# A change to a kernel

A Trainium2 kernel in raw Bass. Each change is traced through the code before it is run; then its result is given, and at the end why.

## The inputs

From the reference program:

~~~python
D_MODEL = 1024
BATCH = 1
SEQ = 1024
DEPTH = 1
DEC_BATCH = 8
DEC_SEQ = 4
PAST_LEN = 1024
PAGE_SIZE = 128
N_BRANCH = 4
BR_WIDTH = D_MODEL // 4
CHUNK = 128
A_GROUPS = 4
A_GDIM = BR_WIDTH // A_GROUPS
SC_WIDTH = 3
CF_WIDTH = 31
SB_HEADS = 4
SB_HDIM = BR_WIDTH // SB_HEADS
SB_BIAS_INIT = -6.0
Q_BLOCK = 128
D_FF = 2816
FFN_CONV = 3
PLE_DIM = 256
EPS = 1e-6
A_COLS = 2 * BR_WIDTH
B_COLS = 3 * BR_WIDTH
C_COLS = 2 * BR_WIDTH
D_COLS = 3 * BR_WIDTH
G_COLS = N_BRANCH * D_MODEL
IN_COLS = A_COLS + B_COLS + C_COLS + D_COLS + G_COLS
SPLITS = (A_COLS, A_COLS + B_COLS, A_COLS + B_COLS + C_COLS, A_COLS + B_COLS + C_COLS + D_COLS)
kernel_name = "hybrid_gated_branch_decoder_step"
~~~

The reference program's inputs, by name, type and shape:

~~~text
x_prompt: float32 [1, 1024, 1024]
x_sample: float32 [8, 4, 1024]
p_prompt: float32 [1, 1, 1024, 256]
p_sample: float32 [1, 8, 4, 256]
cache_k: float32 [1, 80, 128, 4, 64]
cache_v: float32 [1, 80, 128, 4, 64]
page_table: int32 [8, 8]
state_conv_b: float32 [1, 8, 2, 256]
state_conv_c: float32 [1, 8, 30, 256]
state_ffn_conv: float32 [1, 8, 2, 5632]
g_mix: float32 [1, 1024]
w_in: float32 [1, 1024, 6656]
ln_v_g: float32 [1, 256]
ln_v_b: float32 [1, 256]
w_sp: float32 [1, 4, 128, 128]
b_sp: float32 [1, 4, 128]
conv_b_w: float32 [1, 3, 256]
conv_c_w: float32 [1, 31, 256]
ln_c_g: float32 [1, 256]
ln_c_b: float32 [1, 256]
sb_bias: float32 [1, 4]
w_br: float32 [1, 4, 256, 1024]
w_o: float32 [1, 1024, 1024]
g_ffn: float32 [1, 1024]
w_up: float32 [1, 1024, 5632]
ffn_conv_w: float32 [1, 3, 5632]
w_down: float32 [1, 2816, 1024]
g_ple: float32 [1, 1024]
w_ple_gate: float32 [1, 1024, 1024]
w_ple: float32 [1, 256, 1024]
g_final: float32 [1024]
~~~

## The kernel

This version passes the check below. Parts that the changes do not touch are left out, as marked.

~~~python
from contextlib import ExitStack
import numpy as np
import concourse.bass as bass
from concourse import mybir
F32 = mybir.dt.float32
F32R = mybir.dt.float32r
I32 = mybir.dt.int32
ALU = mybir.AluOpType
ACT = mybir.ActivationFunctionType
P = 128
D_MODEL = 1024
KT = D_MODEL // P
TP = 1024
NB, TS = 8, 4
NS = NB * TS
T = TP + NS
CH = T // 3
NCH = 3
PC = TP - 2 * CH
W = 256
HEADS, HD = 4, 64
# ... lines 22 to 26 left out
N_PAGES, PAGE = 8, 128
N_PHYS = 80
EPS = 1e-6
N_MIX = 20
N_GATE = 32
QC = 512
NEG = -1.0e30
CW = 31
# ... lines 35 to 44 left out
def hybrid_layer(nc, d):
    units = units_of_prompt()
    NU = len(units)
    STEPS = NU + 1 + N_PAGES
    ctx = ExitStack()
    with ctx:
        def sem(name):
            return ctx.enter_context(nc.semaphore(name))
        base = 16512
        def at(name, shape, dt, offset):
            size = int(np.prod(shape[1:])) * 4
            assert offset % 32 == 0 and base + offset + size <= 229344, (name, offset, size)
            return nc.alloc_sbuf_tensor_at(name, shape, dt, offset=base + offset)
        w_raw = at("w_raw", [P, 2, 1280], F32, 0)
        w_hi = at("w_hi", [P, 2, 1280], F32R, 10240)
        w_lo = at("w_lo", [P, 2, 1280], F32R, 20480)
        h_hi = at("h_hi", [P, KT, T], F32R, 30720)
        h_lo = at("h_lo", [P, KT, T], F32R, 64512)
        C0 = 98304
# ... lines 64 to 70 left out
        M0 = C0 + 9088
        X = at("X", [P, KT, T], F32, M0)
        Q0 = M0 + 33792
# ... lines 74 to 77 left out
        one_col = small[:, 110:111]
        conv_b_w = small[:, 41:47]
        conv_c_w = small[:, 47:47 + 2 * CW]
        q = at("q", [P, 2, T], F32, M0)
# ... lines 82 to 87 stand in the diff
        spl = at("softplus", [P, 3, QC], F32, Q0 + 21504)
# ... lines 89 to 101 stand in the diff
        qbd = at("qbd", [P, 2, NB, 2, TS], F32, A0 + 3584)
# ... lines 103 to 121 stand in the diff
        acc = at("conv_sum", [P, LC - CW + 1], F32, Q0 + 27680)
        cv = at("cv", [P, 2, T], F32, Q0 + 8608)
        csq = at("csq", [P, 2, CH], F32, Q0 + 27680)
        cstd = at("cstd", [P, CH], F32, Q0 + 27680 + 2816)
        slots = at("slots", [P, 2, 2, 2, T], F32R, Q0 + 32896)
# ... lines 127 to 144 left out
        ps = ctx.enter_context(nc.psum_tensor("ps", [P, 8, 512], F32))
        w_in = [sem("w_in0"), sem("w_in1")]
        w_high = sem("w_high")
        w_split = sem("w_split")
# ... lines 149 to 153 left out
        a_full = sem("a_full")
        a_read = sem("a_read")
# ... lines 156 to 160 left out
        n_std = sem("n_std")
        n_t = sem("n_t")
        n_hi = sem("n_hi")
# ... lines 164 to 170 stand in the diff
        later_full, t_ready = sem("later_full"), sem("t_ready")
        a_ready, pv_done = sem("a_ready"), sem("pv_done")
        o_read = sem("o_read")
        kp_in = [sem(f"kp_in{g}") for g in range(2)]
        vp_in = sem("vp_in")
        states_in = sem("states_in")
# ... lines 177 to 183 left out
        va_stat, va_std, va_done = sem("va_stat"), sem("va_std"), sem("va_done")
        mix_full, mix_read = sem("mix_full"), sem("mix_read")
        tables_masked = sem("tables_masked")
        pads_ready = sem("pads_ready")
# ... lines 188 to 198 left out
        phases = [("w_mix", 0, N_MIX, 1024), ("w_gate", 0, N_GATE, 1280), ("w_o", 0, KT, 1024)]
# ... lines 200 to 204 left out
        first_tile = []
        n_tiles = 0
        for _, _, n, _ in phases:
# ... lines 208 to 211 left out
        for name, _, n, _ in phases:
# ... lines 213 to 219 left out
        def tokens(c):
            return slice(c * CH, (c + 1) * CH)
# ... lines 222 to 224 left out
        def sample_states(buf, pad):
            a = pad + TP
            return buf[:, a:a + NB * (pad + TS)].rearrange("p (b t) -> p b t", b=NB)[:, :, :pad]
# ... lines 228 to 246 left out
        def offset(i):
            _, qc, kb = units[i]
            return max(0, kb * P - qc * QC)
        def width(i):
            return slice(offset(i), QC) if i < NU else slice(0, P)
# ... lines 252 to 255 left out
        def is_last(i):
            return units[i][2] == 0 if i < NU else i == STEPS - 1
        def on_diagonal(i):
            return units[i][2] * P >= units[i][1] * QC if i < NU else i == NU
# ... lines 260 to 270 stand in the diff
            return sum(1 for j in range(min(i, STEPS)) if is_last(j))
        def pages(engine, g, cache, ring, landed):
            page = N_PAGES - 1 - g
            for b in range(NB):
                phys = engine.value_load(ptab[0:1, b * N_PAGES + page:b * N_PAGES + page + 1],
                                         min_val=0, max_val=N_PHYS - 1)
                src = d[cache][bass.ds(phys, 1)].rearrange("a p n -> p (a n)")
                engine.dma_start(ring[:, b, :], src).then_inc(landed, 16)
        block = ctx.enter_context(nc.Block())
        @block.sync
        def _(sp):
            def weights(ph, p0=0, p1=None):
                name, t0, n, cols = phases[ph]
                b = first_tile[ph]
                p1 = n // 2 if p1 is None else p1
# ... lines 286 to 289 left out
                with sp.Fori(p0, p1) as p:
                    for j in range(2):
                        sp.wait_ge(w_split, p * 2 + (b + j - 1))
                        one(p, j)
            sp.dma_start(X[:, :, tokens(0)], d["x"][0]).then_inc(x_in[0], 16)
            for name, dst in (("small", small), ("mean1024", mean1024), ("mean256", mean256),
                              ("ident", ident), ("ffn_w", ffn_w), ("ffn_state", ffn_state)):
                sp.dma_start(dst[:], d[name]).then_inc(consts_in, 16)
            for j in range(2):
                sp.dma_start(X[:, :, tokens(1 + j)], d["x"][1 + j]).then_inc(x_in[1 + j], 16)
                sp.dma_start(w_raw[:, j, 0:1024], d["w_mix"][j]).then_inc(w_in[j], 16)
            for name, dst in (("tri", tri), ("comp", comp), ("causal", causal), ("own", own),
# ... lines 302 to 334 stand in the diff
            sp.wait_ge(g_used, 3 * 24)
            for p in range(13, 16):
                weights(1, p, p + 1)
                for m in range(3 * (p - 13), min(KT, 3 * (p - 12))):
                    sp.dma_start(x_again[:, m, :].rearrange("p (c n) -> p c n", c=NCH),
                                 d["x"][:, :, m, :].rearrange("c p n -> p c n")).then_inc(x2_in, 16)
            for ph in range(2, PLE):
                weights(ph)
                if ph == UP[-1]:
                    sp.wait_ge(d_read, 3 * d_tiles(DOWN[-1]))
                    for t in range(2):
                        sp.dma_start(p_in[t][:], d["p"][:, t, :]).then_inc(p_land, 16)
            weights(PLE)
            for c in range(NCH):
                for h in range(2):
                    sp.wait_ge(n_t, 24 * 3 + 8 * c + 4 * h + 4)
                    t = slice(4 * h, 4 * h + 4)
                    sp.dma_start(d["y"][t, :, tokens(c)].rearrange("t p n -> p t n"),
                                 X[:, t, tokens(c)]).then_inc(out_y, 16)
            sp.wait_ge(out_y, 16 * 6)
        @block.gpsimd
        def _(pool):
            def lows(n, c):
                nt = norm_bufs[n][3]
                for t in range(KT):
                    if t in DVE_LOWS:
                        continue
                    i = 8 * (NCH * n + c) + t
# ... lines 363 to 379 stand in the diff
                            s, first = done_with[ph - 1]
                            pool.wait_ge(s, 3 * (first + phases[ph - 1][2] - 1 + j))
                        one(0, j)
                        if norm is not None:
# ... lines 384 to 386 left out
                s, first = done_with[ph]
                with pool.Fori(p0, p1) as p:
                    for j in range(2):
                        pool.wait_ge(s, p * 6 + 3 * (first + j - 1))
# ... lines 391 to 401 stand in the diff
                               ).then_inc(tables_masked, 1)
# ... lines 403 to 409 stand in the diff
        def _(pe):
            def product(j, blocks, rhs_hi, rhs_lo, out, full):
                last = 3 * len(blocks) - 1
                m = 0
                for i, b in enumerate(blocks):
                    wh = w_hi[:, j, b * P:(b + 1) * P]
                    wl = w_lo[:, j, b * P:(b + 1) * P]
                    for w_, r_ in ((wh, rhs_hi(i)), (wh, rhs_lo(i)), (wl, rhs_hi(i))):
                        mm = pe.matmul(out, w_, r_, start=(m == 0), stop=(m == last))
                        m += 1
                mm.then_inc(full, 1)
            def norm_sum(n, c):
                m = NCH * n + c
                pe.wait_ge(n_add, adds(n, 8 * c + 7 if n == 0 else 21 + c))
                if m >= 2:
# ... lines 425 to 431 stand in the diff
                            norm_sum(0, c1)
                    if c == 0:
                        pe.wait_ge(w_split, p * 2 + (b + j + 1))
                    if norm is not None:
                        for t in (6, 7):
                            pe.wait_ge(*lows_done(KT * (NCH * norm + c) + t))
                    if norm != 0:
# ... lines 439 to 446 stand in the diff
                        pe.wait_ge(d_read, dn * 3 + (c - 2))
                    if first is not None:
                        first(c)
                    product(j, blocks, lambda i: rhs_hi(i, c), lambda i: rhs_lo(i, c),
                            ps[:, 3 + c, 0:CH], d_full)
# ... lines 452 to 455 left out
            def transpose(src, n, bank):
                blk = n % 9
                w_ = P if blk < 8 else NS
                if n >= 2:
                    pe.wait_ge(tr_read, n - 1)
                for t in range(2):
                    mm = pe.transpose(ps[0:w_, bank, t * P:(t + 1) * P],
                                      src[:, t, blk * P:blk * P + w_], ident[:])
                mm.then_inc(tr_full, 1)
# ... lines 465 to 473 left out
            def scores(i):
                if i >= NU:
                    pe.wait_ge(z_read, i)
                elif i >= 2:
                    pe.wait_ge(z_read, i - 1)
                bank = z_bank(i)
                if i < NU:
# ... lines 481 to 484 left out
                    mm = pe.matmul(ps[:, bank, width(i)], k[r, h // 2, kc], q[r, h // 2, qs],
                                   start=True, stop=True)
                elif i == NU:
                    pe.wait_ge(qk_ready, 2)
                    for hp in range(2):
# ... lines 490 to 506 stand in the diff
                pe.wait_ge(sp_ready, i + 1)
                n = keys(i)
                if i < NU:
                    out = ps[:, chain_bank(i), width(i)]
                    pe.matmul(out, tri_r[:], spl_hi[:, i % 3, width(i)], start=is_first(i),
                              stop=False, skip_group_check=True)
                    pe.matmul(out, tri_r[:], spl_lo[:, i % 3, width(i)], start=False,
                              stop=is_last(i), skip_group_check=True).then_inc(later_full, 1)
                    return
                pe.matmul(ps[:, chain_bank(i), width(i)], tri[0:n, :], bufs(i)[2][0:n, width(i)],
                          start=is_first(i), stop=is_last(i), skip_group_check=True
                          ).then_inc(later_full, 1)
            def rest(i):
                pe.wait_ge(t_ready, i + 1)
                if i < NU and not is_last(i):
                    for part in (spl_hi, spl_lo):
                        pe.matmul(ps[:, chain_bank(i), width(i)], comp_r[:],
                                  part[:, i % 3, width(i)], start=False, stop=False,
                                  skip_group_check=True)
                elif not is_last(i):
                    n = keys(i)
                    pe.matmul(ps[:, chain_bank(i), width(i)], comp[0:n, :],
                              bufs(i)[2][0:n, width(i)], start=False, stop=False,
                              skip_group_check=True)
            def values(i):
                pe.wait_ge(a_ready, i + 1)
                if is_first(i) and chains_before(i):
                    pe.wait_ge(o_read, chains_before(i))
                if i < NU:
                    h, qc, kb = units[i]
                    r = HD * (h % 2)
                    mm = pe.matmul(ps[r:r + HD, 7, width(i)], vT[:, kb, h * HD:(h + 1) * HD],
                                   av[:, i % 3, width(i)], start=is_first(i), stop=is_last(i),
                                   skip_group_check=True)
# ... lines 541 to 578 stand in the diff
                    pe.wait_ge(tables_masked, 2)
                if m >= 2:
                    pe.wait_ge(mix_read, m - 1)
                if m < 4:
                    t, half = m // 2, m % 2
                    for c4 in range(4):
                        for g in range(2):
                            f = (2 * t + g) * 64
                            mm = pe.matmul(ps[64 * g:64 * g + 64, 4 + 2 * half,
# ... lines 588 to 590 left out
                else:
                    for t in range(2):
                        for g in range(2):
                            f = (2 * t + g) * 64
                            mm = pe.matmul(ps[64 * g:64 * g + 64, 4, t * NS:(t + 1) * NS],
# ... lines 596 to 611 stand in the diff
            pe.wait_ge(z_read, STEPS)
            def norm_of_c(m):
                if m >= 2 * NCH:
                    return
                c = m // 2
                if m % 2 == 0:
                    pe.wait_ge(c_conv, 2)
                    for t in range(2):
                        mm = pe.matmul(ps[:, 6, 0:CH], mean256[:], cv[:, t, tokens(c)],
                                       start=(t == 0), stop=(t == 1))
                    mm.then_inc(c_mean, 1)
                else:
                    pe.wait_ge(c_sq, c + 1)
                    for t in range(2):
                        mm = pe.matmul(ps[:, 7, 0:CH], mean256[:], csq[:, t, :],
# ... lines 627 to 716 left out
        def _(act):
# ... lines 718 to 735 left out
            def squares_and_norm(n, ph):
# ... lines 737 to 745 left out
                highs(n, 0)
                squares_of_tile(n, p, 1, d_read, count, (2,))
# ... lines 748 to 771 stand in the diff
                for t in range(KT):
                    i = KT * c + t
                    square(0, i, i % 3, X[:, t, tokens(c)])
            act.preload_act_table_set("sqrt_and_others")
# ... lines 776 to 788 left out
            def softplus_part(i):
                w, n = width(i), keys(i)
                z, out = bufs(i)[0][0:n, w], bufs(i)[1][0:n, w]
                act.wait_ge(z_read, i + 1)
                if i >= 2:
                    act.wait_ge(sp_high if i < NU else sp_ready, i - 1)
                act.activation(out, z, ACT.Abs).then_inc(lch, 1)
                act.wait_ge(lch, 2 * i + 1)
                act.activation(out, out, ACT.Exp, scale=-1.0).then_inc(lch, 1)
                act.wait_ge(lch, 2 * i + 2)
                act.activation(out, out, ACT.Ln, bias=one_col[0:n]).then_inc(l_ready, 1)
            def weights_of(i):
                w, n = width(i), keys(i)
                act.wait_ge(t_ready, i + 1)
                if i >= 3:
                    act.wait_ge(pv_done, i - 2)
                act.activation(bufs(i)[3][0:n, w], bufs(i)[0][0:n, w], ACT.Exp
                               ).then_inc(a_ready, 1)
            act.preload_act_table_set("natural_log_exp_and_others")
            for i in range(-2, NU + 2):
                if i >= 2:
# ... lines 810 to 843 stand in the diff
                act.wait_ge(prod_done, t + 1)
                act.dma_start(d["b_last"][t], last_cols(pb[:, t, :], 2)).then_inc(out_state, 16)
            for t in range(2):
                act.wait_ge(prod_done, t + 3)
                act.dma_start(d["c_last"][t], last_cols(pcv[:, t, :], CW - 1)
# ... lines 849 to 934 left out
        def _(dve):
            chain = [0]
            def link(ins):
                ins.then_inc(dch, 1)
                chain[0] = chain[0] + 1
                dve.wait_ge(dch, chain[0])
# ... lines 941 to 1026 left out
            for hp in range(2):
                dve.wait_ge(a_read, 3 * (hp + 1))
                for h2 in range(2):
                    r = slice(64 * h2, 64 * h2 + 64)
                    ins = dve.tensor_copy(qbd[r, hp, :, h2, :], as_samples(q[r, hp, TP:T]))
            ins.then_inc(qk_ready, 1)
# ... lines 1033 to 1040 stand in the diff
            def biased(i):
                w, n = width(i), keys(i)
                dve.wait_ge(z_full, i + 1)
                if 5 <= i < NU:
                    dve.wait_ge(a_ready, i - 4)
                elif i >= NU:
                    dve.wait_ge(a_ready, i - 3)
# ... lines 1048 to 1055 left out
            def exponent(i):
                w, n = width(i), keys(i)
                dve.wait_ge(later_full, i + 1)
                z = bufs(i)[0][0:n, w]
                bank = 3 + units[i][0] % 2 if i < NU else 3
                dve.wait_ge(z_read, i + 1)
                ins = dve.tensor_tensor(z, z, ps[0:n, bank, w], ALU.subtract)
                if on_diagonal(i):
                    link(ins)
                    m = bufs(i)[0][0:n, offset(i) if i < NU else 0:][:, 0:P]
                    ins = dve.tensor_tensor(m, m, (causal if i < NU else own)[0:n, 1, :], ALU.add)
                ins.then_inc(t_ready, 1)
            def softplus(i):
# ... lines 1069 to 1075 stand in the diff
                    dve.wait_ge(pv_done, i - 4)
                z, ln_part, out, _ = bufs(i)
                ins = dve.scalar_tensor_tensor(out=out[0:n, w], in0=z[0:n, w], scalar=0.0,
                                               in1=ln_part[0:n, w], op0=ALU.max, op1=ALU.add)
                if on_diagonal(i):
                    link(ins)
                    m = out[0:n, offset(i) if i < NU else 0:][:, 0:P]
                    ins = dve.tensor_tensor(m, m, (causal if i < NU else own)[0:n, 0, :], ALU.mult)
                if i < NU:
                    link(ins)
                    dve.tensor_copy(spl_hi[:, i % 3, w], spl[:, i % 3, w]).then_inc(sp_high, 1)
                else:
                    ins.then_inc(sp_ready, 1)
            def output(i):
                dve.wait_ge(pv_done, i + 1)
                if i < NU:
                    h, qc, _ = units[i]
                    r = slice(HD * (h % 2), HD * (h % 2) + HD)
                    dve.tensor_copy(q[r, h // 2, qc * QC:(qc + 1) * QC], ps[r, 7, :]
                                    ).then_inc(o_read, 1)
                else:
                    for hp in range(2):
                        for h2 in range(2):
                            r = slice(64 * h2, 64 * h2 + 64)
                            src = ps[r, 7, hp * 64:(hp + 1) * 64].rearrange(
                                "p (b h t) -> p b h t", b=NB, h=2)[:, :, h2, :]
                            ins = dve.tensor_copy(as_samples(q[r, hp, TP:T]), src)
                    ins.then_inc(o_read, 1)
# ... lines 1104 to 1113 left out
            def into_slot(s, src):
                link(dve.tensor_copy(slot_hi[:, s], src))
                dve.tensor_tensor(slot_lo[:, s], src, slot_hi[:, s], ALU.subtract
                                  ).then_inc(slot_ready, 1)
            def times_side(n, buf, pad, t):
                dve.wait_ge(a_read, 3 * (n + 1))
                dve.tensor_tensor(buf[:, pad:pad + TP], buf[:, pad:pad + TP], side[:, t, 0:TP],
                                  ALU.mult)
                dve.tensor_tensor(sample_cols(buf, pad), sample_cols(buf, pad),
                                  as_samples(side[:, t, TP:T]), ALU.mult).then_inc(prod_done, 1)
# ... lines 1124 to 1131 left out
            def mixed(m):
                dve.wait_ge(mix_full, m + 1)
                if m < 4:
# ... lines 1135 to 1142 left out
                    link(dve.tensor_tensor(u[:, t, part], u[:, t, part], va[:, t, part], ALU.mult))
                else:
                    dve.tensor_tensor(va[:, :, TP:T],
                                      ps[:, 4, 0:2 * NS].rearrange("p (t n) -> p t n", t=2),
# ... lines 1147 to 1194 stand in the diff
                m = bass.ds(p * 2 + j, 1)
                for c in range(NCH):
                    dve.wait_ge(a_read, p * 6 + ((a + j) * 3 + c + 1))
                    dve.wait_ge(d_full, p * 6 + ((dn + j) * 3 + c + 1))
                    g = gate[:, c, :]
                    dve.tensor_tensor(g, g, ps[:, 3 + c, 0:CH], ALU.mult).then_inc(d_read, 1)
# ... lines 1201 to 1249 left out
            for br in range(4):
# ... lines 1251 to 1255 left out
                elif br == 2:
                    for m in range(KT):
                        merge(m // 2, m % 2, a, dn, False)
                        c = m // 2
                        if c < NCH and m % 2 == 0:
                            dve.wait_ge(c_mean, c + 1)
                            for t in range(2):
                                ins = dve.tensor_tensor(cv[:, t, tokens(c)], cv[:, t, tokens(c)],
# ... lines 1264 to 1266 left out
                        elif c < NCH:
                            dve.wait_ge(c_std, c + 1)
                            link(dve.reciprocal(cstd[:], cstd[:]))
                            for t in range(2):
                                ins = dve.tensor_tensor(cv[:, t, tokens(c)], cv[:, t, tokens(c)],
# ... lines 1272 to 1357 left out
    w_in, w_br, w_up, w_down = i["w_in"][0], i["w_br"][0], i["w_up"][0], i["w_down"][0]
    a0, b0, c0, d0, g0 = 0, 512, 1280, 1792, 2560
# ... lines 1360 to 1362 left out
    w_mix = np.concatenate([tiles(w_in, o, o + n * P) for o, n in mix])
# ... lines 1364 to 1392 left out
    later = (q_ > k_).astype(f)
    causal = np.stack([later, np.where(q_ > k_, 0, NEG).astype(f)], axis=1)
    col = np.arange(P)
# ... lines 1396 to 1403 left out
    lnv = np.stack([np.broadcast_to(i[n][0], (P, W)) for n in ("ln_v_g", "ln_v_b")], axis=1)
    w_sp, b_sp = i["w_sp"][0], i["b_sp"][0]
    bsp = np.broadcast_to(b_sp.reshape(2, 2, 1, P), (2, 2, 64, P)).reshape(2, P, P).transpose(1, 0, 2)
    bss = np.broadcast_to(bsp[:, :, None, :TS], (P, 2, NB, TS)).reshape(P, 2, NS)
    wss = np.zeros((NB, TS, 4, NB, TS), f)
# ... lines 1409 to 1417 left out
        cache_v=i["cache_v"][0].reshape(N_PHYS, P, W),
        state_b=i["state_conv_b"][0].reshape(NB, 2, 2, P).transpose(2, 3, 0, 1),
        state_c=i["state_conv_c"][0].reshape(NB, CW - 1, 2, P).transpose(2, 3, 0, 1),
        lnv=lnv, wsp=w_sp.transpose(2, 0, 1), bsp=bsp, bss=bss, wss=wss.reshape(NS, 4, NS),
        w_mix=flat(w_mix), w_gate=flat(np.concatenate(gates)), w_o=flat(tiles(i["w_o"][0], 0, D_MODEL)),
# ... lines 1423 to 1451 left out
~~~

## The check

Each version is built for the chip and then run in the instruction-level simulator with its race detector on. The run must end, and the outputs must be finite and agree with the reference within bounds. A version can fail by a data race, a semaphore race, a deadlock, NaN or inf, wrong values, a read of memory that it has not written, or a refusal by the build. The simulator fills memory that was never written with NaN and refuses most reads of bytes that still belong to an earlier tile.

## Change 1, to the kernel above

~~~diff
--- before.py
+++ after.py
@@ -82,6 +82,7 @@
         k = at("k", [P, 2, T], F32, M0 + 8448)
         v = at("v", [P, 2, T], F32, M0 + 16896)
         vT = at("vT", [P, 9, W], F32, Q0)
+        vT_new = at("vT_new", [P, W], F32, Q0 + 32768)
         zb = at("zb", [P, 4, QC], F32, Q0 + 9216)
         zb_more = at("zb_more", [P, QC], F32, M0 + 23040)
         le = at("le", [P, 2, QC], F32, Q0 + 17408)
@@ -89,13 +90,13 @@
         spl_hi = at("softplus_hi", [P, 3, QC], F32R, M0 + 16896)
         spl_lo = at("softplus_lo", [P, 3, QC], F32R, Q0 + 21504)
         av = at("attend", [P, 3, QC], F32, Q0 + 27648)
-        tri_r = at("tri_r", [P, P], F32R, Q0 + 62720)
-        comp_r = at("comp_r", [P, P], F32R, Q0 + 63232)
-        k_pages = at("k_pages", [P, 2, NB, 2 * PAGE], F32, Q0 + 33792)
-        v_pages = at("v_pages", [P, NB, W], F32, Q0 + 50176)
-        A0 = Q0 + 58368
+        k_pages = at("k_pages", [P, 2, NB, 2 * PAGE], F32, Q0 + 42240)
+        v_pages = at("v_pages", [P, NB, W], F32, Q0 + 62976)
+        A0 = Q0 + 58624
         tri = at("tri", [P, P], F32, A0)
         comp = at("comp", [P, P], F32, A0 + 512)
+        tri_r = at("tri_r", [P, P], F32R, A0)
+        comp_r = at("comp_r", [P, P], F32R, A0 + 512)
         causal = at("causal", [P, 2, P], F32, A0 + 1024)
         own = at("own", [P, 2, P], F32, A0 + 2048)
         bcol = at("bcol", [P, P], F32, A0 + 3072)
@@ -103,19 +104,19 @@
         ptab = at("ptab", [1, NB * N_PAGES], I32, A0 + 4096)
         le_s = at("le_s", [P, 2, P], F32, Q0 + 19232)
         zb_s = at("zb_s", [P, 4, P], F32, Q0 + 20256)
-        spl_s = at("softplus_s", [P, 2, P], F32, Q0 + 22304)
-        av_s = at("attend_s", [P, 3, P], F32, Q0 + 23328)
-        va = at("va", [P, 2, T], F32, M0 + 16896)
+        spl_s = at("softplus_s", [P, 3, P], F32, Q0 + 22304)
+        av_s = at("attend_s", [P, 3, P], F32, Q0 + 23840)
+        va = at("va", [P, 2, T], F32, Q0 + 33792)
         side = at("side", [P, 2, T], F32, M0 + 8448)
         u = at("u", [P, 2, T], F32, M0 + 25344)
-        vaT = at("vaT", [P, 8, W], F32, Q0 + 62720)
+        vaT = at("vaT", [P, 8, W], F32, M0 + 16896)
         vaT_new = at("vaT_new", [P, W], F32, Q0 + 31744)
-        lnv = at("lnv", [P, 2, W], F32, Q0 + 24864)
-        wsp = at("wsp", [P, 4, P], F32, Q0 + 26912)
-        bsp = at("bsp", [P, 2, P], F32, Q0 + 28960)
-        bss = at("bss", [P, 2, NS], F32, Q0 + 29984)
-        wss = at("wss", [NS, 4, NS], F32, Q0 + 30240)
-        stat = at("stat", [P, 9, 8], F32, Q0 + 30752)
+        lnv = at("lnv", [P, 2, W], F32, Q0 + 25376)
+        wsp = at("wsp", [P, 4, P], F32, Q0 + 27424)
+        bsp = at("bsp", [P, 2, P], F32, Q0 + 29472)
+        bss = at("bss", [P, 2, NS], F32, Q0 + 30496)
+        wss = at("wss", [NS, 4, NS], F32, Q0 + 30752)
+        stat = at("stat", [P, 9, 8], F32, Q0 + 31264)
         pb = at("pb", [P, 2, LB], F32, Q0)
         pcv = at("pc", [P, 2, LC], F32, Q0 + 8608)
         bg = at("bg", [P, 2, T], F32, Q0 + 19232)
@@ -164,7 +165,9 @@
         n_lo, n_lo_dve = sem("n_lo"), sem("n_lo_dve")
         tr_full, tr_read = sem("tr_full"), sem("tr_read")
         qk_ready = sem("qk_ready")
+        va_act = sem("va_act")
         sp_high = sem("sp_high")
+        new_kept = sem("new_kept")
         z_full, z_read = sem("z_full"), sem("z_read")
         lch = sem("lch")
         l_ready, sp_ready = sem("l_ready"), sem("sp_ready")
@@ -260,11 +263,16 @@
         SLOTS = N_PAGES + 3
         def va_block(blk):
             return vaT[:, blk, :] if blk < 8 else vaT_new[0:NS, :]
+        MM = 3 * KT
+        SHARE = 4 * NCH * MM // NU
+        def chunk_done_by(i):
+            v, left = divmod(SHARE * i, MM)
+            return (6 + (v - 1) // NCH, (v - 1) % NCH) if left == 0 and 1 <= v <= 4 * NCH else None
         def bufs(i):
             if i < NU:
                 return (zb_more if i % 5 == 4 else zb[:, i % 5]), le[:, i % 2], spl[:, i % 3], \
                     av[:, i % 3]
-            return zb_s[:, i % 4], le_s[:, i % 2], spl_s[:, i % 2], av_s[:, i % 3]
+            return zb_s[:, i % 4], le_s[:, i % 2], spl_s[:, i % 3], av_s[:, i % 3]
         def z_bank(i):
             return 5 + i % 2 if i < NU else 5
         def chains_before(i):
@@ -302,33 +310,31 @@
                               ("bcol", bcol), ("ptab", ptab)):
                 sp.dma_start(dst[:], d[name]).then_inc(att_in, 16)
             weights(0, 1, 4)
-            for n in range(8, 10):
-                sp.wait_ge(w_split, n - 1)
-                sp.dma_start(w_raw[:, n % 2, 0:1024], d["w_mix"][n]).then_inc(w_in[n % 2], 16)
             sp.wait_ge(att_in, 16 * 6)
             def keys_of(g):
                 pages(sp, g, "cache_kT", k_pages[:, g % 2], kp_in[g % 2])
             keys_of(0)
             keys_of(1)
             pages(sp, 0, "cache_v", v_pages, vp_in)
-            sp.wait_ge(o_read, chains_before(NU))
+            for n in range(8, 13):
+                sp.wait_ge(w_split, n - 1)
+                sp.dma_start(w_raw[:, n % 2, 0:1024], d["w_mix"][n]).then_inc(w_in[n % 2], 16)
+            sp.wait_ge(new_kept, 1)
             for name, dst in (("lnv", lnv), ("wsp", wsp), ("bsp", bsp), ("bss", bss), ("wss", wss)):
                 sp.dma_start(dst[:], d[name]).then_inc(mixc_in, 16)
+            for t in range(2):
+                sp.dma_start(sample_states(pb[:, t, :], 2), d["state_b"][t]).then_inc(states_in, 16)
+                sp.dma_start(sample_states(pcv[:, t, :], CW - 1), d["state_c"][t]
+                             ).then_inc(states_in, 16)
+            tile_at = {0: 13, 2: 14, 3: 15, 5: 16, 6: 17, 8: 18, 9: 19}
             for s in range(SLOTS):
-                n = s + 9
-                if n >= 10:
+                if s in tile_at:
+                    n = tile_at[s]
                     sp.wait_ge(w_split, n - 1)
                     sp.dma_start(w_raw[:, n % 2, 0:1024], d["w_mix"][n]).then_inc(w_in[n % 2], 16)
                 if 2 <= s + 1 < N_PAGES:
                     sp.wait_ge(z_full, NU + s + 1)
                     keys_of(s + 1)
-                if s == 2:
-                    sp.wait_ge(pv_done, NU + 1)
-                    for t in range(2):
-                        sp.dma_start(sample_states(pb[:, t, :], 2), d["state_b"][t]
-                                     ).then_inc(states_in, 16)
-                        sp.dma_start(sample_states(pcv[:, t, :], CW - 1), d["state_c"][t]
-                                     ).then_inc(states_in, 16)
             weights(1, 0, 13)
             sp.wait_ge(slot_ready, 4)
             sp.wait_ge(out_state, 16 * 4)
@@ -363,17 +369,18 @@
                     pool.wait_ge(n_hi, i + 1)
                     pool.tensor_tensor(h_lo[:, t, tokens(c)], nt[:, t % 4, :],
                                        h_hi[:, t, tokens(c)], ALU.subtract).then_inc(n_lo, 1)
+            def split_tile(ph, p, j):
+                cols, b = phases[ph][3], first_tile[ph]
+                pool.wait_ge(w_in[j], p * 16 + 16 * (b // 2 + 1))
+                raw, hi, lo = w_raw[:, j, 0:cols], w_hi[:, j, 0:cols], w_lo[:, j, 0:cols]
+                pool.tensor_tensor(hi, raw, one_col.to_broadcast([P, cols]), ALU.mult
+                                   ).then_inc(w_high, 1)
+                pool.wait_ge(w_high, p * 2 + (b + j + 1))
+                pool.tensor_tensor(lo, raw, hi, ALU.subtract).then_inc(w_split, 1)
             def split(ph, p0=0, p1=None, norm=None):
-                _, _, n, cols = phases[ph]
-                b = first_tile[ph]
-                p1 = n // 2 if p1 is None else p1
+                p1 = phases[ph][2] // 2 if p1 is None else p1
                 def one(p, j):
-                    pool.wait_ge(w_in[j], p * 16 + 16 * (b // 2 + 1))
-                    raw, hi, lo = w_raw[:, j, 0:cols], w_hi[:, j, 0:cols], w_lo[:, j, 0:cols]
-                    pool.tensor_tensor(hi, raw, one_col.to_broadcast([P, cols]), ALU.mult
-                                       ).then_inc(w_high, 1)
-                    pool.wait_ge(w_high, p * 2 + (b + j + 1))
-                    pool.tensor_tensor(lo, raw, hi, ALU.subtract).then_inc(w_split, 1)
+                    split_tile(ph, p, j)
                 if p0 == 0:
                     for j in range(2):
                         if ph > 0:
@@ -391,11 +398,17 @@
                         one(p, j)
             pool.wait_ge(consts_in, 16 * 6)
             split(0, 0, 4, norm=0)
-            for i in range(NU):
-                w = width(i)
-                pool.wait_ge(sp_high, i + 1)
-                pool.tensor_tensor(spl_lo[:, i % 3, w], spl[:, i % 3, w], spl_hi[:, i % 3, w],
-                                   ALU.subtract).then_inc(sp_ready, 1)
+            for i in range(-1, NU + 2):
+                j = i + 1
+                if j < NU:
+                    w = width(j)
+                    pool.wait_ge(sp_high, j + 1)
+                    pool.tensor_tensor(spl_lo[:, j % 3, w], spl[:, j % 3, w], spl_hi[:, j % 3, w],
+                                       ALU.subtract).then_inc(sp_ready, 1)
+                if chunk_done_by(i) is not None and chunk_done_by(i)[1] == NCH - 1:
+                    n = chunk_done_by(i)[0] + 2
+                    pool.wait_ge(a_full, 3 * (n - 1))
+                    split_tile(0, n // 2, n % 2)
             pool.wait_ge(mixc_in, 16 * 5)
             pool.affine_select(out=wsp[:], in_=wsp[:], compare_op=ALU.is_ge, fill=0.0, base=0,
                                pattern=[[0, 4], [1, P]], channel_multiplier=-1
@@ -403,7 +416,7 @@
             pool.affine_select(out=wss[:], in_=wss[:], compare_op=ALU.is_ge, fill=0.0, base=0,
                                pattern=[[0, 4], [1, NS]], channel_multiplier=-1
                                ).then_inc(tables_masked, 1)
-            split(0, 4)
+            split(0, 6)
             for ph in range(1, len(phases)):
                 split(ph, norm={UP[0]: 1, PLE: 2}.get(ph))
         @block.tensor
@@ -425,7 +438,7 @@
                     pe.wait_ge(n_std, m - 1)
                 pe.matmul(ps[:, 6 + m % 2, 0:CH], mean1024[:], norm_bufs[n][1][:, c, :],
                           start=True, stop=True).then_inc(n_sum, 1)
-            def a_tile(p, j, b, a, norm=None, after=None):
+            def a_tile(p, j, b, a, norm=None):
                 for c in range(NCH):
                     if norm == 0 and c < 2:
                         for c1 in ((0, 1), (2,))[c]:
@@ -439,8 +452,20 @@
                         pe.wait_ge(a_read, a * 3 + (c - 2))
                     product(j, range(8), lambda i: h_hi[:, i, tokens(c)],
                             lambda i: h_lo[:, i, tokens(c)], ps[:, c, 0:CH], a_full)
-                    if after is not None:
-                        after(c)
+            def mix_part(g0, g1):
+                for g in range(g0, g1):
+                    v, m = divmod(g, MM)
+                    n, c = 6 + v // NCH, v % NCH
+                    if m == 0:
+                        if c == 0:
+                            pe.wait_ge(w_split, n + 1)
+                        pe.wait_ge(a_read, 3 * n + c - 2)
+                    blk, kind = divmod(m, 3)
+                    w_ = (w_lo if kind == 2 else w_hi)[:, n % 2, blk * P:(blk + 1) * P]
+                    r_ = (h_lo if kind == 1 else h_hi)[:, blk, tokens(c)]
+                    mm = pe.matmul(ps[:, c, 0:CH], w_, r_, start=(m == 0), stop=(m == MM - 1))
+                    if m == MM - 1:
+                        mm.then_inc(a_full, 1)
             def d_tile(j, dn, blocks, rhs_hi, rhs_lo, norm=None, first=None):
                 for c in range(NCH):
                     if not (isinstance(dn, int) and dn == 0):
@@ -490,17 +515,19 @@
                         mm = pe.matmul(ps[0:NS, bank, hp * 64:(hp + 1) * 64], k[:, hp, TP:T],
                                        qbd[:, hp].rearrange("p b h t -> p (b h t)"),
                                        start=True, stop=True)
-                else:
-                    g = i - NU - 1
+                mm.then_inc(z_full, 1)
+            def page_scores(i, piece):
+                g = i - NU - 1
+                hp, b = divmod(piece, NB)
+                if piece == 0:
+                    pe.wait_ge(z_read, i)
                     pe.wait_ge(kp_in[g % 2], 16 * NB * (g // 2 + 1))
-                    for hp in range(2):
-                        for b in range(NB):
-                            col = hp * 64 + b * 8
-                            mm = pe.matmul(ps[:, bank, col:col + 8],
-                                           k_pages[:, g % 2, b, hp * PAGE:(hp + 1) * PAGE],
-                                           qbd[:, hp, b].rearrange("p h t -> p (h t)"),
-                                           start=True, stop=True)
-                mm.then_inc(z_full, 1)
+                col = hp * 64 + b * 8
+                mm = pe.matmul(ps[:, z_bank(i), col:col + 8],
+                               k_pages[:, g % 2, b, hp * PAGE:(hp + 1) * PAGE],
+                               qbd[:, hp, b].rearrange("p h t -> p (h t)"), start=True, stop=True)
+                if piece == 2 * NB - 1:
+                    mm.then_inc(z_full, 1)
             def chain_bank(i):
                 return 3 + units[i][0] % 2 if i < NU else 3
             def later(i):
@@ -541,38 +568,36 @@
                 elif i == NU:
                     for hp in range(2):
                         mm = pe.matmul(ps[:, 7, hp * 64:(hp + 1) * 64],
-                                       vT[0:NS, 8, hp * P:(hp + 1) * P],
+                                       vT_new[0:NS, hp * P:(hp + 1) * P],
                                        bufs(i)[3][0:NS, hp * 64:(hp + 1) * 64],
                                        start=(hp == 0), stop=False, skip_group_check=True)
-                else:
-                    g = i - NU - 1
+                mm.then_inc(pv_done, 1)
+            def page_values(i, piece):
+                g = i - NU - 1
+                hp, b = divmod(piece, NB)
+                if piece == 0:
+                    pe.wait_ge(a_ready, i + 1)
                     pe.wait_ge(vp_in, 16 * NB * (g + 1))
-                    for hp in range(2):
-                        for b in range(NB):
-                            col = hp * 64 + b * 8
-                            mm = pe.matmul(ps[:, 7, col:col + 8],
-                                           v_pages[:, b, hp * P:(hp + 1) * P],
-                                           bufs(i)[3][:, col:col + 8], start=False,
-                                           stop=is_last(i), skip_group_check=True)
-                mm.then_inc(pv_done, 1)
+                col = hp * 64 + b * 8
+                mm = pe.matmul(ps[:, 7, col:col + 8], v_pages[:, b, hp * P:(hp + 1) * P],
+                               bufs(i)[3][:, col:col + 8], start=False, stop=is_last(i),
+                               skip_group_check=True)
+                if piece == 2 * NB - 1:
+                    mm.then_inc(pv_done, 1)
             for i in range(-3, NU + 4):
+                third = SHARE // 3
                 if i + 3 < NU:
                     scores(i + 3)
                 if 0 <= i < NU:
+                    mix_part(SHARE * i, SHARE * i + third)
                     later(i)
+                    mix_part(SHARE * i + third, SHARE * i + 2 * third)
                 if i >= 4:
                     values(i - 4)
                 if 1 <= i <= NU:
                     rest(i - 1)
-            def turn(s):
-                if s <= N_PAGES:
-                    scores(NU + s)
-                if 2 <= s:
-                    rest(NU + s - 2)
-                if 1 <= s <= N_PAGES + 1:
-                    later(NU + s - 1)
-                if 2 <= s:
-                    values(NU + s - 2)
+                if 0 <= i < NU:
+                    mix_part(SHARE * i + 2 * third, SHARE * (i + 1))
             def spatial(m):
                 if m == 0:
                     pe.wait_ge(va_done, 9)
@@ -596,16 +621,28 @@
                                            vaT_new[0:NS, f:f + 64], wss[:, 2 * t + g, :],
                                            start=True, stop=True)
                 mm.then_inc(mix_full, 1)
-            for n in range(6, 18):
-                def between(c):
-                    x = 3 * (n - 6) + c
-                    if c == 0 and n - 6 < SLOTS:
-                        turn(n - 6)
-                    if 6 <= x < 15:
-                        transpose(va, x + 3, 4 + 2 * (x % 2))
-                    if 21 <= x < 26:
-                        spatial(x - 21)
-                a_tile(n // 2, n % 2, 0, n, after=between)
+            for x in range(8 * NCH):
+                s, second = divmod(x, 2)
+                step = NU + s - 2 if second else NU + s
+                pieces = 1 <= step - NU <= N_PAGES
+                if second and NU <= step < STEPS:
+                    rest(step)
+                if second and 1 <= s <= N_PAGES + 1:
+                    later(NU + s - 1)
+                if step == NU:
+                    if second:
+                        pe.wait_ge(new_kept, 1)
+                    (values if second else scores)(step)
+                if pieces:
+                    for m in range(2 * NB):
+                        (page_values if second else page_scores)(step, m)
+                mix_part((4 * NCH + x) * MM, (4 * NCH + x + 1) * MM)
+                if 1 <= x < 10:
+                    if x == 1:
+                        pe.wait_ge(va_act, 1)
+                    transpose(va, x + 8, 4 + 2 * (x % 2))
+                if 14 <= x < 19:
+                    spatial(x - 14)
             for n in range(18, 20):
                 a_tile(n // 2, n % 2, 0, n)
             pe.wait_ge(o_read, chains_before(STEPS))
@@ -748,24 +785,24 @@
                 for c in (1, 2):
                     root(n, c)
                     highs(n, c)
-            def evacuate(a, dst, func=ACT.Copy, after_first=lambda: None):
+            def evacuate_chunk(a, c, dst, func=ACT.Copy):
+                act.wait_ge(a_full, a * 3 + (c + 1))
+                act.activation(dst[:, tokens(c)], ps[:, c, 0:CH], func).then_inc(a_read, 1)
+            def evacuate(a, dst, func=ACT.Copy, after=lambda c: None):
                 for c in range(NCH):
-                    act.wait_ge(a_full, a * 3 + (c + 1))
-                    act.activation(dst[:, tokens(c)], ps[:, c, 0:CH], func).then_inc(a_read, 1)
-                    if c == 0:
-                        after_first()
-            def evacuate_padded(a, dst, pad, after_first=lambda: None):
+                    evacuate_chunk(a, c, dst, func)
+                    after(c)
+            def evacuate_padded(a, dst, pad, after=lambda c: None):
                 for c in range(NCH):
                     act.wait_ge(a_full, a * 3 + (c + 1))
                     if c < NCH - 1:
                         act.activation(dst[:, pad + c * CH:pad + (c + 1) * CH], ps[:, c, 0:CH],
                                        ACT.Copy).then_inc(a_read, 1)
-                        if c == 0:
-                            after_first()
                     else:
                         act.activation(dst[:, pad + c * CH:pad + TP], ps[:, c, 0:PC], ACT.Copy)
                         act.activation(sample_cols(dst, pad), as_samples(ps[:, c, PC:CH]),
                                        ACT.Copy).then_inc(a_read, 1)
+                    after(c)
             act.wait_ge(consts_in, 16 * 6)
             def squares_of_chunk(c):
                 act.wait_ge(x_in[c], 16)
@@ -810,34 +847,39 @@
                     weights_of(i - 2)
                 if i + 2 < NU:
                     softplus_part(i + 2)
-            def turn(s):
-                if s < SLOTS:
+                if chunk_done_by(i) is not None:
+                    n, c = chunk_done_by(i)
+                    evacuate_chunk(n, c, (va if n < 8 else u)[:, n % 2, :])
+            act.wait_ge(a_read, 3 * 10)
+            act.activation(va[:], va[:], ACT.Gelu_apprx_tanh).then_inc(va_act, 1)
+            act.activation(u[:], u[:], ACT.Gelu_apprx_tanh).then_inc(va_act, 1)
+            def turn(n, c):
+                s, second = divmod(3 * (n - 10) + c, 2)
+                if not second and s <= N_PAGES:
                     act.preload_act_table_set("natural_log_exp_and_others")
-                    if s <= N_PAGES:
-                        softplus_part(NU + s)
-                    if 1 <= s <= N_PAGES + 1:
-                        weights_of(NU + s - 1)
-                    if 1 <= s - 2 < N_PAGES:
-                        act.wait_ge(pv_done, NU + s - 1)
-                        pages(act, s - 2, "cache_v", v_pages, vp_in)
+                    softplus_part(NU + s)
+                if second and 1 <= s <= N_PAGES + 1:
+                    act.preload_act_table_set("natural_log_exp_and_others")
+                    weights_of(NU + s - 1)
+                if second and 1 <= s - 2 < N_PAGES:
+                    act.wait_ge(pv_done, NU + s - 1)
+                    pages(act, s - 2, "cache_v", v_pages, vp_in)
             act.wait_ge(out_kv, 16 * 2)
-            for n in range(6, 8):
-                evacuate(n, va[:, n % 2, :], ACT.Gelu_apprx_tanh, lambda: turn(n - 6))
-            for n in range(8, 10):
-                evacuate(n, u[:, n % 2, :], ACT.Gelu_apprx_tanh, lambda: turn(n - 6))
             act.wait_ge(pads_ready, 4)
             for t in range(2):
-                evacuate_padded(10 + 2 * t, pb[:, t, :], 2, lambda: turn(4 + 2 * t))
-                evacuate(11 + 2 * t, side[:, t, :], ACT.Copy, lambda: turn(5 + 2 * t))
-                if t == 0:
+                n = 10 + 2 * t
+                evacuate_padded(n, pb[:, t, :], 2, lambda c: turn(n, c))
+                evacuate(n + 1, side[:, t, :], ACT.Copy, lambda c: turn(n + 1, c))
+                if t == 1:
                     act.wait_ge(va_stat, 9)
                     act.activation(stat[:, 0:8, 4:5], stat[:, 0:8, 7:8], ACT.Sqrt, bias=eps_col)
                     act.activation(stat[0:NS, 8:9, 4:5], stat[0:NS, 8:9, 7:8], ACT.Sqrt,
                                    bias=eps_col[0:NS]).then_inc(va_std, 1)
             for t in range(2):
-                evacuate_padded(14 + 2 * t, pcv[:, t, :], CW - 1, lambda: turn(8 + 2 * t))
+                n = 14 + 2 * t
+                evacuate_padded(n, pcv[:, t, :], CW - 1, lambda c: turn(n, c))
                 act.wait_ge(prod_done, t + 1)
-                evacuate(15 + 2 * t, side[:, t, :], ACT.Sigmoid, lambda: turn(9 + 2 * t))
+                evacuate(n + 1, side[:, t, :], ACT.Sigmoid, lambda c: turn(n + 1, c))
             act.wait_ge(va_done, 9)
             act.dma_start(d["va_out"], vaT_new[0:NS, :]).then_inc(out_va, 16)
             for t in range(2):
@@ -1033,8 +1075,8 @@
             dve.tensor_copy(tri_r[:], tri[:])
             dve.tensor_copy(comp_r[:], comp[:]).then_inc(qk_ready, 1)
             for n in range(9):
+                dve.wait_ge(tr_full, n + 1)
                 w_ = P if n < 8 else NS
-                dve.wait_ge(tr_full, n + 1)
                 dve.tensor_copy(vT[0:w_, n, :], ps[0:w_, 6 + n % 2, 0:W]).then_inc(tr_read, 1)
             dve.wait_ge(tr_read, 9)
             dve.wait_ge(out_kv, 16 * 2)
@@ -1069,7 +1111,7 @@
                 w, n = width(i), keys(i)
                 dve.wait_ge(l_ready, i + 1)
                 if i >= NU:
-                    dve.wait_ge(later_full, i)
+                    dve.wait_ge(z_full, i + 1)
                 elif i + 2 < NU:
                     dve.wait_ge(z_full, i + 3)
                 else:
@@ -1147,48 +1189,47 @@
                                       bss[:], ALU.add).then_inc(mix_read, 1)
                     dve.wait_ge(mix_read, m + 1)
                     link(dve.tensor_tensor(u[:, :, TP:T], u[:, :, TP:T], va[:, :, TP:T], ALU.mult))
-            for s in range(SLOTS + 1):
-                if s <= N_PAGES:
+            dve.tensor_copy(vT_new[0:NS, :], vT[0:NS, 8, :]).then_inc(new_kept, 1)
+            dve.wait_ge(new_kept, 1)
+            for t in range(2):
+                dve.memset(pb[:, t, 0:2], 0.0).then_inc(pads_ready, 1)
+                dve.memset(pcv[:, t, 0:CW - 1], 0.0).then_inc(pads_ready, 1)
+            for x in range(3 * 8):
+                s, second = divmod(x, 2)
+                if not second and s <= N_PAGES:
                     biased(NU + s)
-                if 1 <= s <= N_PAGES + 1:
-                    exponent(NU + s - 1)
-                if s <= N_PAGES:
                     softplus(NU + s)
-                if s == N_PAGES + 2:
-                    output(STEPS - 1)
-                    dve.wait_ge(o_read, chains_before(STEPS))
-                    into_slot(0, q[:])
-                    into_slot(1, u[:])
-                if 2 <= s < 5:
-                    for n in range(9 + 3 * (s - 2), 9 + 3 * (s - 1)):
-                        blk = n - 9
-                        rows = P if blk < 8 else NS
-                        dve.wait_ge(tr_full, n + 1)
-                        link(dve.tensor_copy(va_block(blk), ps[0:rows, 4 + 2 * ((n - 3) % 2), 0:W]))
-                        dve.bn_stats(stat[0:rows, blk, 0:6], va_block(blk)).then_inc(tr_read, 1)
-                        dve.wait_ge(tr_read, n + 1)
-                        dve.bn_aggr(stat[0:rows, blk, 6:8], stat[0:rows, blk, 0:6]
-                                    ).then_inc(va_stat, 1)
-                if s == 3:
-                    dve.wait_ge(pv_done, NU + 1)
-                    for t in range(2):
-                        dve.memset(pb[:, t, 0:2], 0.0).then_inc(pads_ready, 1)
-                        dve.memset(pcv[:, t, 0:CW - 1], 0.0).then_inc(pads_ready, 1)
-                if s == 6:
+                if second:
+                    if 1 <= s <= N_PAGES + 1:
+                        exponent(NU + s - 1)
+                    if s == N_PAGES + 2:
+                        output(STEPS - 1)
+                        dve.wait_ge(o_read, chains_before(STEPS))
+                        into_slot(0, q[:])
+                        into_slot(1, u[:])
+                if 1 <= x < 10:
+                    blk = x - 1
+                    rows = P if blk < 8 else NS
+                    dve.wait_ge(tr_full, x + 9)
+                    link(dve.tensor_copy(va_block(blk), ps[0:rows, 4 + 2 * (x % 2), 0:W]))
+                    dve.bn_stats(stat[0:rows, blk, 0:6], va_block(blk)).then_inc(tr_read, 1)
+                    dve.wait_ge(tr_read, x + 9)
+                    dve.bn_aggr(stat[0:rows, blk, 6:8], stat[0:rows, blk, 0:6]
+                                ).then_inc(va_stat, 1)
+                if x == 8:
+                    dve.wait_ge(states_in, 16 * 4)
+                    times_side(11, pb[:, 0, :], 2, 0)
+                if x == 13:
                     dve.wait_ge(mixc_in, 16 * 5)
                     dve.wait_ge(va_std, 1)
                     for blk in range(9):
                         normed_block(blk)
-                    dve.wait_ge(states_in, 16 * 4)
-                    times_side(11, pb[:, 0, :], 2, 0)
-                if s == 7:
-                    for m in range(3):
-                        mixed(m)
-                if s == 8:
-                    mixed(3)
-                    mixed(4)
                     times_side(13, pb[:, 1, :], 2, 1)
-                if s == 10:
+                if 14 <= x < 19:
+                    if x == 14:
+                        dve.wait_ge(va_act, 2)
+                    mixed(x - 14)
+                if x == 19:
                     times_side(15, pcv[:, 0, :], CW - 1, 0)
             times_side(17, pcv[:, 1, :], CW - 1, 1)
             def merge(p, j, a, dn, first, gate=gate):
~~~

### Trace

**1. Hunks in order.**
- Buffers: `vT_new` added; `tri_r`/`comp_r` now share bytes with `tri`/`comp`; `k_pages`, `v_pages`, A0, `va`, `vaT` and the small tables move; `spl_s` grows to 3 slots.
- Semaphores `va_act` and `new_kept` are added, with `MM`, `SHARE` and `chunk_done_by`.
- SP: cache pages before tiles 8–12, then `new_kept`, the tables and states, then `tile_at`.
- Pool: `split_tile`, called inside the prompt loop.
- PE: `mix_part`, `page_scores`, `page_values`, a new decode loop over x = 0..23.
- ACT: `evacuate_chunk`, in-place Gelu, `turn(n, c)`.
- DVE: `softplus` wait, `vT_new` copy, pads, the x loop.

**2. Space, in bytes.** Q0 = 98304+9088+33792 = 141184, so the limit is Q0+71648. `va` 33792..42240, `k_pages` 42240..58624, A0 tables 58624..62976 (`ptab` ends the last 256), `v_pages` 62976..71168. It fits by 480. Small tables: `le_s` 19232, `zb_s` 20256, `spl_s` 22304..23840, `av_s`..25376, `lnv`..27424, `wsp`..29472, `bsp`..30496, `bss`..30752, `wss`..31264, `stat`..31552, `vaT_new` 31744..32768, `vT_new`..33792. No live pair overlaps. The norm buffers are left out and are not judged.

**3. Shared `tri`/`tri_r`.** `dve.tensor_copy(tri_r[:], tri[:])` now has exactly equal input and output. The Trainium skill's VectorE page warns about partial overlap in two-port mode; with an equal address each element is read before its own write. The decode matmuls then read the rounded matrix through `tri`. Do the values change? The masks look like plain 0/1 data, though the lines making `tri` are left out.

**4. Share arithmetic.** Four heads, with 4 key blocks for query chunk 0 and 8 for chunk 1, give NU = 48. MM = 24, SHARE = 288//48 = 6, a third is 2. One chunk takes 4 units. `chunk_done_by(4)` = (6,0), (12) = (6,2), (48) = (9,2). PE covers 6·48 = 288 = 12 chunks. ACT runs i to 49 and Pool to 49, so i = 48 is reached on both.

**5. PSUM banks 0–2.** For n=6, c=0 `pe.wait_ge(a_read, 3 * n + c - 2)` asks 16, that is chunk 15, the bank's previous user. For n=9, c=2 it asks 27, chunk 26. Prompt units use banks 3 to 7 only, so the interleaved groups do not clear one another's bits.

**6. Weight buffers in the prompt.** Pool at i=12 waits `a_full` 21 (tile 6 finished) and splits tile 8 into buffer 0; PE needs it at unit 24 (`w_split` 9). At i=24, tile 9 on 24; i=36, tile 10 on 27; i=48, tile 11 on 30. `split(0, 6)` begins at tile 12, waiting 36-3 = 33, tile 10. SP loads tile n after `w_split` n-1, which frees that raw half. Tile 12 asks 11, given at i=36, before SP reaches `new_kept`. Consistent.

**7. Can the prompt deadlock?** ACT at i=4 waits `a_full` 19 at the end of PE unit 3. Unit 3 needs `scores(6)`, `sp_ready` 4 and `t_ready` 3. ACT has already issued `softplus_part(6)` at i=4 and part 3 at i=1. Pool needs `sp_high` 13+1 before its i=12 wait, and the PE matmuls it awaits need only `sp_ready` 12. Every need lies earlier. The DVE prompt loop is left out.

**8. `vT_new` and early reuse.** `vT_new` covers half of `av[2]`, read by unit 47. The copy follows the prompt's outputs in DVE order; `output` waits `pv_done` i+1, so 48 for the last unit, and PE matmuls complete in order. `pb`/`pcv` cover `vT`, `zb` and part of `le`, with `vT` block 8 at Q0+8192. SP's state DMAs follow `new_kept`, and DVE waits `new_kept` itself before its memsets. The pads and `sample_states` are disjoint bytes. PE waits `new_kept` before `values(48)`.

**9. `va`, `u`, `vaT`.** `va` sits above `av`, and `u` at M0+25344 starts after `v` and `zb_more`. ACT waits `a_read` 30 before Gelu reads its own writes; PE waits `va_act` 1 before the transpose at x=1, DVE 2 at x=14. `vaT` covers `spl_hi` and `zb_more`, whose last reads precede `pv_done` 48. `side` covers `k`; tile 11's `a_full` comes after `scores(48)` on PE. `into_slot` at x=21 covers `va` and pages, after `output` waits `pv_done` STEPS.

**10. Decode loop, x = 0, 1, 5, 7, 21.** x=0: scores(48) on `z_read` 48. x=1: `later(48)`. x=5: `rest(48)`, `later(49)`, `values(48)`. x=7: page 0 values. x=21: step 56 = STEPS-1. DVE's `exponent(48)` at x=1 gives `t_ready` 49 for x=5. ACT's `turn` at x=7 loads page g=1 after `pv_done` 50, which is page 0's last read. `rest` precedes `later` in bank 3, and the next `rest` waits `t_ready`.

**11. `spl_s` with the new wait.** `softplus(51)` reuses the slot of 48. It waits `z_full` 52, raised by `page_scores(51)` at x=6, after `rest(48)` at x=5. Three slots and this wait agree. `zb_s` (4) and `av_s` (3) keep matching counts: `a_ready` i-3 and `pv_done` i-2.

**12. Transposes and spatial.** n = x+8 = 9..17 gives blocks 0..8. Banks 6, 4, 6... match DVE's `4 + 2 * (x % 2)`, and `tr_full` x+9 = n+1. Bank 4's last prompt reader is `exponent(47)`; PE's `rest(47)` waited `t_ready` 48. Bank 6 was freed by `z_read` 48.

**13. SP and late waits.** s=1: keys 2 on `z_full` 50 (x=2), needed at x=6. s=2: tile 14 on `w_split` 13, needing `a_full` 33 (x=2). s=6: tile 17 on 16, needing tile 13 finished (x=11), used at x=21; keys 7 on 55 (x=12), used at x=16. ACT computes `va_std` after x=11 with `va_stat` 9 from x=9; DVE takes it at x=13; PE needs `va_done` at x=14. Sigmoid into `side` for n=15 waits `prod_done` 1 (x=8), n=17 waits 2 (x=13). No cycle appears.

**14. Weighing.** No printed line leaves a fault open. The riskiest access is DVE's `pcv` memset over `vT` block 8, closed by `dve.wait_ge(new_kept, 1)`. Residual risk lies in left-out lines: norm buffers under the moved tables and the DVE prompt order. The forecast is a pass.

Verdict before the run: it passes the check (chance of passing: 77 in 100).

### Result

The version read memory that it had not written, or went out of bounds.

~~~text
RuntimeError: Attempt to read data for sbuf tensor tri_76 (id: 33) accessed memory that's potentially conflicting with
  - tri_r_78 (line 57, 
~~~

## Trying a fix

The message refuses a read through `tri` (tri_76, id 33) because its bytes conflict with `tri_r` (tri_r_78); line 57 is given with `tri_r_78`, and the text is cut there. The change puts `tri_r` on A0 and `comp_r` on A0 + 512, exactly over `tri` and `comp`. DVE's copies make the rounded tensors the owners. Decode's `later(48)`, at x=3, then reads `tri[0:n, :]`, and `rest(49)` would read `comp[0:n, :]` the same way. Step 3 noted the shared bytes but asked only about values. A repair can write `tri` and `comp` again after the prompt's last rounded read and before `later(48)`. Copying back on DVE does that for both; separate storage needs 1024 bytes, and the 480 above `v_pages` are too few for it.

~~~diff
--- before.py
+++ after.py
@@ -1190,4 +1190,6 @@
                     dve.wait_ge(mix_read, m + 1)
                     link(dve.tensor_tensor(u[:, :, TP:T], u[:, :, TP:T], va[:, :, TP:T], ALU.mult))
+            dve.tensor_copy(tri[:], tri_r[:])
+            dve.tensor_copy(comp[:], comp_r[:])
             dve.tensor_copy(vT_new[0:NS, :], vT[0:NS, 8, :]).then_inc(new_kept, 1)
             dve.wait_ge(new_kept, 1)
~~~

Each copy reads the current owner and makes the fp32 tensor the owner again. The prompt's last `output` waits for `pv_done` 48, behind the final `tri_r` and `comp_r` matmuls, and `sp_ready` 49 follows the copies before `later(48)`. No space or count changes. Likely 0/1 masks survive rounding. The same-address copy resembles the accepted `spl` to `spl_lo` write. The remaining risk is a second ownership or ordering fault in left-out lines; a pass is more likely. Chance of passing: 76 in 100.

The patched version passed the check.

The run confirms that the refused read came after the rounding copies, which still stand. `rest(48)`, at x=5, is the first to read `comp`, before the quoted `rest(49)`. The DVE order around the prompt's last `output` was guessed from left-out lines. Copying the bytes onto themselves changes only their owner, so the check is quiet while the values stay the same. It adds two copies, keeps the overlap, and was not run on a chip.

## Why change 1 failed

The simulator refuses most reads, under one name, of bytes that still belong to a tensor of another name. Before the change, `Q0 + 62720` and `Q0 + 63232` kept the rounded tables apart.

On a chip the harm looks absent, likely: the copy's input and output coincide exactly, whereas the VectorE page's wrong copies had shifted, partial overlap. The prompt already uses `tri_r` with no low part, so rounding is presumably exact for that table. Not run.

The trace in hindsight. Step 3 went wrong. It saw that "The decode matmuls then read the rounded matrix through `tri`" and asked only whether values change. It assumed that a harmless value makes a legal read.

Step 2's "No live pair overlaps" is false for `tri`/`tri_r` and `comp`/`comp_r`.

Step 10 also miscounts. `exponent(48)` and `later(48)` need `1 <= s`, so both come at x=3, not x=1. `rest(48)` at x=5 still follows them, so nothing hangs on it. Step 14's "No printed line leaves a fault open" is false, since `tri_r` at `A0` and the read of `tri[0:n, :]` are both printed; it named the `pcv` memset as the riskiest access, past the shared tables.

To carry over. When a change gives two named buffers the same address, list every later read under the old name after the first write under the new one. In this simulator most such reads are refused, even where the values would come out right, unless those bytes have first been written again under the old name.
